# A change to a kernel

A Trainium2 kernel in Tile. Each change is traced through the code before it is run; then its result is given, and at the end why.

## The reference

~~~python
import jax, jax.numpy as jnp
from jax import lax
import numpy as np
D_MODEL = 1024
BATCH = 1
SEQ = 512
DEPTH = 1
GRID_W = 64
EPS = 1e-6
NEG_INF = -1e30
NA_HEADS = 8
NA_HEAD_DIM = 64
NA_WIN_H = 8
NA_WIN_W = 16
NA_QBLOCK_W = 16
NA_BAND_W = NA_QBLOCK_W + NA_WIN_W
NA_WIDTH = NA_HEADS * NA_HEAD_DIM
MLA_HEADS = 8
MLA_QK_NOPE = 64
MLA_QK_ROPE = 32
MLA_V_DIM = 64
MLA_Q_LORA = 256
MLA_KV_LORA = 128
MLA_QBLOCK = 128
MLA_WIDTH = MLA_HEADS * MLA_V_DIM
ROPE_THETA = 10000.0
MIX_WIDTH = NA_WIDTH + MLA_WIDTH
D_IN = 3 * NA_WIDTH + MLA_Q_LORA + MLA_KV_LORA + MLA_QK_ROPE
D_FF = 2816
kernel_name = "hybrid_na_mla_macaron_block"
def rms_norm(x, g):
    xf = x.astype(jnp.float32)
    y = xf * lax.rsqrt(jnp.mean(xf * xf, axis=-1, keepdims=True) + EPS)
    return (y * g.astype(jnp.float32)).astype(x.dtype)
def swiglu(h, w_gu, w_down):
    gate, up = jnp.split(h @ w_gu, 2, axis=-1)
    return (jax.nn.silu(gate) * up) @ w_down
def grid_rope_tables(seq):
    t = jnp.arange(seq)
    row = (t // GRID_W).astype(jnp.float32)
    col = (t % GRID_W).astype(jnp.float32)
    n_freq = MLA_QK_ROPE // 4
    inv_freq = 1.0 / (ROPE_THETA ** (jnp.arange(n_freq, dtype=jnp.float32) / n_freq))
    ang = jnp.concatenate([row[:, None] * inv_freq[None, :], col[:, None] * inv_freq[None, :]], axis=-1)
    return jnp.cos(ang), jnp.sin(ang)
def apply_rope(x, cos, sin):
    xf = x.astype(jnp.float32)
    x1, x2 = jnp.split(xf, 2, axis=-1)
    return jnp.concatenate([x1 * cos - x2 * sin, x2 * cos + x1 * sin], axis=-1).astype(x.dtype)
def neighbourhood_attention(q, k, v, rpb):
    B, S, H, D = q.shape
    R = S // GRID_W
    KH = min(NA_WIN_H, R)
    NCB = GRID_W // NA_QBLOCK_W
    rows = jnp.arange(R)
    row_start = jnp.clip(rows - KH // 2, 0, R - KH)
    key_rows = row_start[:, None] + jnp.arange(KH)
    c0 = jnp.arange(NCB) * NA_QBLOCK_W
    band_start = jnp.clip(c0 - NA_WIN_W // 2, 0, GRID_W - NA_BAND_W)
    key_cols = band_start[:, None] + jnp.arange(NA_BAND_W)
    q_cols = c0[:, None] + jnp.arange(NA_QBLOCK_W)
    win_start = jnp.clip(q_cols - NA_WIN_W // 2, 0, GRID_W - NA_WIN_W)
    kc = key_cols[:, None, :]
    col_mask = (kc >= win_start[..., None]) & (kc < win_start[..., None] + NA_WIN_W)
    row_off = key_rows - rows[:, None] + (NA_WIN_H - 1)
    col_off = jnp.clip(kc - q_cols[:, :, None] + (NA_WIN_W - 1), 0, 2 * NA_WIN_W - 2)
    bias = rpb.astype(jnp.float32)[:, row_off[:, None, None, :, None], col_off[None, :, :, None, :]]
    bias = bias.transpose(1, 2, 0, 3, 4, 5)
    bias = jnp.where(col_mask[:, None, :, None, :], bias, NEG_INF)
    qg = q.reshape(B, R, NCB, NA_QBLOCK_W, H, D)
    ridx = key_rows[:, None, :, None]
    cidx = key_cols[None, :, None, :]
    kg = k.reshape(B, R, GRID_W, H, D)[:, ridx, cidx]
    vg = v.reshape(B, R, GRID_W, H, D)[:, ridx, cidx]
    s = jnp.einsum('brnqhd,brnijhd->brnhqij', qg, kg).astype(jnp.float32) * (D ** -0.5)
    s = s + bias[None]
    sh = s.shape
    p = jax.nn.softmax(s.reshape(sh[:-2] + (sh[-2] * sh[-1],)), axis=-1).reshape(sh)
    o = jnp.einsum('brnhqij,brnijhd->brnqhd', p.astype(v.dtype), vg)
    return o.reshape(B, S, H * D)
def latent_attention(c_q, c_kv, k_rope, q_norm_g, w_uq, kv_norm_g, w_ukv, cos, sin):
    B, S, _ = c_q.shape
    H = MLA_HEADS
    q = (rms_norm(c_q, q_norm_g) @ w_uq).reshape(B, S, H, MLA_QK_NOPE + MLA_QK_ROPE)
    q_nope, q_rot = jnp.split(q, [MLA_QK_NOPE], axis=-1)
    kv = (rms_norm(c_kv, kv_norm_g) @ w_ukv).reshape(B, S, H, MLA_QK_NOPE + MLA_V_DIM)
    k_nope, v = jnp.split(kv, [MLA_QK_NOPE], axis=-1)
    q_rot = apply_rope(q_rot, cos[:, None, :], sin[:, None, :])
    k_rot = apply_rope(k_rope, cos, sin)
    scale = (MLA_QK_NOPE + MLA_QK_ROPE) ** -0.5
    nqb = S // MLA_QBLOCK
    def block(args):
        qn, qr = args
        s = (jnp.einsum('bqhd,bkhd->bhqk', qn, k_nope)
             + jnp.einsum('bqhd,bkd->bhqk', qr, k_rot)).astype(jnp.float32) * scale
        p = jax.nn.softmax(s, axis=-1)
        return jnp.einsum('bhqk,bkhd->bqhd', p.astype(v.dtype), v)
    qn_b = q_nope.reshape(B, nqb, MLA_QBLOCK, H, MLA_QK_NOPE).swapaxes(0, 1)
    qr_b = q_rot.reshape(B, nqb, MLA_QBLOCK, H, MLA_QK_ROPE).swapaxes(0, 1)
    o = lax.map(block, (qn_b, qr_b))
    return o.swapaxes(0, 1).reshape(B, S, H * MLA_V_DIM)
def setup_inputs(seed: int = 0) -> dict:
    key = jax.random.key(seed)
    ks = iter(jax.random.split(key, 32))
    def w(shape, fan_in):
        return jax.random.normal(next(ks), shape, jnp.float32) * (fan_in ** -0.5)
    def gain(n):
        return 1.0 + 0.05 * jax.random.normal(next(ks), (DEPTH, n), jnp.float32)
    L = DEPTH
    return {
        "x": jax.random.normal(next(ks), (BATCH, SEQ, D_MODEL), jnp.float32),
        "ffn1_pre_g": gain(D_MODEL),
        "ffn1_w_gu": w((L, D_MODEL, 2 * D_FF), D_MODEL),
        "ffn1_w_down": w((L, D_FF, D_MODEL), D_FF),
        "ffn1_post_g": gain(D_MODEL),
        "mix_pre_g": gain(D_MODEL),
        "w_in": w((L, D_MODEL, D_IN), D_MODEL),
        "na_rpb": 0.1 * jax.random.normal(next(ks), (L, NA_HEADS, 2 * NA_WIN_H - 1, 2 * NA_WIN_W - 1), jnp.float32),
        "mla_q_norm_g": gain(MLA_Q_LORA),
        "mla_w_uq": w((L, MLA_Q_LORA, MLA_HEADS * (MLA_QK_NOPE + MLA_QK_ROPE)), MLA_Q_LORA),
        "mla_kv_norm_g": gain(MLA_KV_LORA),
        "mla_w_ukv": w((L, MLA_KV_LORA, MLA_HEADS * (MLA_QK_NOPE + MLA_V_DIM)), MLA_KV_LORA),
        "na_out_norm_g": gain(NA_WIDTH),
        "mla_out_norm_g": gain(MLA_WIDTH),
        "w_out": w((L, MIX_WIDTH, D_MODEL), MIX_WIDTH),
        "mix_post_g": gain(D_MODEL),
        "ffn2_pre_g": gain(D_MODEL),
        "ffn2_w_gu": w((L, D_MODEL, 2 * D_FF), D_MODEL),
        "ffn2_w_down": w((L, D_FF, D_MODEL), D_FF),
        "ffn2_post_g": gain(D_MODEL),
    }
def reference(x, ffn1_pre_g, ffn1_w_gu, ffn1_w_down, ffn1_post_g, mix_pre_g, w_in, na_rpb,
              mla_q_norm_g, mla_w_uq, mla_kv_norm_g, mla_w_ukv, na_out_norm_g, mla_out_norm_g,
              w_out, mix_post_g, ffn2_pre_g, ffn2_w_gu, ffn2_w_down, ffn2_post_g):
    B, S, _ = x.shape
    cos, sin = grid_rope_tables(S)
    split_at = [NA_WIDTH, 2 * NA_WIDTH, 3 * NA_WIDTH,
                3 * NA_WIDTH + MLA_Q_LORA, 3 * NA_WIDTH + MLA_Q_LORA + MLA_KV_LORA]
    h = x
    for l in range(DEPTH):
        f = swiglu(rms_norm(h, ffn1_pre_g[l]), ffn1_w_gu[l], ffn1_w_down[l])
        h = h + 0.5 * rms_norm(f, ffn1_post_g[l])
        z = rms_norm(h, mix_pre_g[l]) @ w_in[l]
        q_na, k_na, v_na, c_q, c_kv, k_rope = jnp.split(z, split_at, axis=-1)
        hs = (B, S, NA_HEADS, NA_HEAD_DIM)
        o_na = neighbourhood_attention(q_na.reshape(hs), k_na.reshape(hs), v_na.reshape(hs), na_rpb[l])
        o_mla = latent_attention(c_q, c_kv, k_rope, mla_q_norm_g[l], mla_w_uq[l],
                                 mla_kv_norm_g[l], mla_w_ukv[l], cos, sin)
        mixed = jnp.concatenate([rms_norm(o_na, na_out_norm_g[l]),
                                 rms_norm(o_mla, mla_out_norm_g[l])], axis=-1) @ w_out[l]
        h = h + rms_norm(mixed, mix_post_g[l])
        f = swiglu(rms_norm(h, ffn2_pre_g[l]), ffn2_w_gu[l], ffn2_w_down[l])
        h = h + 0.5 * rms_norm(f, ffn2_post_g[l])
    return h
_drawn_inputs = setup_inputs
def setup_inputs(seed=0):
    import zlib
    import numpy as np
    out = dict(_drawn_inputs(seed))
    spreads = {}
    factors = {'ffn2_post_g': 3.595}
    for name, (base, spread) in spreads.items():
        noise = np.random.default_rng([zlib.crc32(name.encode()), seed]).standard_normal(out[name].shape)
        drawn = base * np.exp(spread * noise) if base else spread * noise
        out[name] = __import__('jax').numpy.asarray(drawn.astype(out[name].dtype))
    for name, factor in factors.items():
        out[name] = (out[name] * factor).astype(out[name].dtype)
    return out
~~~

## The kernel

This version passes the check below.

~~~python
import math
from contextlib import ExitStack
import numpy as np
import concourse.bass as bass
import concourse.tile as tile
from concourse import mybir
from concourse._compat import with_exitstack
F32 = mybir.dt.float32
F32R = mybir.dt.float32r
AF = mybir.ActivationFunctionType
ALU = mybir.AluOpType
AX = mybir.AxisListType
P = 128
D = 1024
S = 512
NT = S // P
KD = D // P
FF = 2816
NFC = FF // P
GW = 64
GR = 8
EPS = 1e-6
NH = 8
TAIL = 4
NA_K0 = (0, 0, 128, 256)
NA_K1 = (256, 384, 512, 512)
PT_OFF = (0, 256, 640, 1024)
PT_Q0 = (0, 0, 128, 256)
PT_Q1 = (256, 384, 512, 512)
class Arena:
    def __init__(self, t, size):
        self.t = t
        self.free = [(0, size)]
        self.used = {}
    def get(self, n, top=False):
        for i, (a, b) in reversed(list(enumerate(self.free))) if top else enumerate(self.free):
            if b - a >= n:
                self.free[i] = (a, b - n) if top else (a + n, b)
                a = b - n if top else a
                self.used[a] = n
                return a, self.t[:, a : a + n]
        raise MemoryError(f"arena: {n} of {self.free}")
    def put(self, a):
        n = self.used.pop(a)
        spans = sorted(self.free + [(a, a + n)])
        out = []
        for lo, hi in spans:
            if lo == hi:
                continue
            if out and out[-1][1] == lo:
                out[-1] = (out[-1][0], hi)
            else:
                out.append((lo, hi))
        self.free = out
class Ring:
    def __init__(self, items):
        self.items = items
        self.i = 0
    def get(self):
        r = self.items[self.i % len(self.items)]
        self.i += 1
        return r
def r_(ap):
    return ap.bitcast(F32R)
@with_exitstack
def hybrid_block(ctx, tc, A, out):
    nc = tc.nc
    ACT, DVE, POOL, PE = nc.scalar, nc.vector, nc.gpsimd, nc.tensor
    NCOL, N32 = 53184, 13824
    sb = ctx.enter_context(tc.tile_pool(name="sb", bufs=1))
    pp = ctx.enter_context(tc.tile_pool(name="pp", bufs=1, space=bass.MemoryType.PSUM))
    dp = ctx.enter_context(tc.tile_pool(name="dp", bufs=1, space=bass.MemoryType.DRAM))
    m32 = Arena(sb.tile([P, N32], F32, name="m32"), N32)
    mem = Arena(sb.tile([P, NCOL - N32], F32R, name="memr").bitcast(F32), NCOL - N32)
    psum = pp.tile([P, 8 * 512], F32, name="psum")
    h1 = dp.tile([S, D], F32, name="h1")
    def bank(i, n=512):
        return psum[:, i * 512 : i * 512 + n]
    def new(n):
        return m32.get(n)[1]
    ident = new(P)
    mask = new(896)
    tbl = mask[:, :S]
    tokt = new(NT * 64).rearrange("p (n c) -> p n c", n=NT)
    gout = new(8)
    ones = new(2)
    ssums = new(16)
    nhalf = new(1)
    stat = Ring([new(8) for _ in range(24)])
    raws = Ring([new(1024) for _ in range(3)])
    his = Ring([mem.get(1024)[1] for _ in range(4)])
    los = Ring([mem.get(1024)[1] for _ in range(4)])
    tmps = Ring([new(1024) for _ in range(3)])
    gbs = Ring([new(1024) for _ in range(2)])
    h = [new(1024) for _ in range(NT)]
    xT_at, xT = mem.get(2 * KD * S)
    xTh = xT[:, : KD * S].rearrange("p (k t) -> p k t", k=KD)
    xTl = xT[:, KD * S :].rearrange("p (k t) -> p k t", k=KD)
    nc.sync.dma_start(ident, A["ident"])
    DVE.memset(nhalf, -0.5)
    DVE.memset(ones, 1.0)
    def load_g(name, n=1024):
        t = gbs.get()
        v = A[name]
        nc.sync.dma_start(t[:, :n], bass.AP(tensor=v.tensor, offset=v.offset, ap=[[0, P], [1, n]]))
        return t
    def split(dst_hi, dst_lo, src):
        ACT.copy(r_(dst_hi), src)
        DVE.tensor_tensor(r_(dst_lo), src, dst_hi, ALU.subtract)
    def load_w(src, n=1024):
        raw = raws.get()[:, :n]
        nc.sync.dma_start(raw, src)
        hi, lo = his.get()[:, :n], los.get()[:, :n]
        split(hi, lo, raw)
        return hi, lo
    def mm(ps, a, b, start, stop):
        PE.matmul(ps, r_(a), r_(b), start=start, stop=stop, skip_group_check=True)
    def mm3(ps, a, b, start, stop):
        mm(ps, a[0], b[0], start, False)
        mm(ps, a[0], b[1], False, False)
        mm(ps, a[1], b[0], False, stop)
    def rstd(ms):
        r = stat.get()[:, 0:1]
        POOL.tensor_tensor(r, ms, nhalf, ALU.pow)
        return r
    def row_rms(src, scratch, scale, eps):
        s = stat.get()
        ACT.activation(scratch, src, AF.Square, scale=scale, accum_out=s[:, 0:1])
        DVE.tensor_scalar(s[:, 1:2], s[:, 0:1], eps, None, ALU.add)
        return rstd(s[:, 1:2])
    def norm_T(n, g, banks):
        t = tmps.get()
        r = row_rms(h[n], t, 1.0 / 32, EPS)
        DVE.scalar_tensor_tensor(t, h[n], r, g, ALU.mult, ALU.mult)
        for hf in range(2):
            b = bank(banks[hf])
            for k in range(4):
                kk = hf * 4 + k
                PE.transpose(b[:, k * P : (k + 1) * P], t[:, kk * P : (kk + 1) * P], ident)
            bv = b.rearrange("p (k t) -> p k t", k=4)
            dh = xTh[:, hf * 4 : hf * 4 + 4, n * P : (n + 1) * P]
            dl = xTl[:, hf * 4 : hf * 4 + 4, n * P : (n + 1) * P]
            split(dh, dl, bv)
    def ffn(w_gu, w_dn, gpost, on_tile, cold):
        blocks = [mem.get(1024) for _ in range(NFC)]
        gT = [(b[1][:, :512], b[1][:, 512:]) for b in blocks]
        def gate_up(cs, halves):
            ws = {}
            for c in cs:
                for u in range(2):
                    hi, lo = load_w(w_gu[2 * c + u])
                    ws[c, u] = (hi.rearrange("p (k j) -> p k j", k=KD), lo.rearrange("p (k j) -> p k j", k=KD))
            pb = {(c, u): bank((2 * c + u) % 4) for c in cs for u in range(2)}
            w = S // halves
            for hf in range(halves):
                t = slice(hf * w, (hf + 1) * w)
                for c in cs:
                    for u in range(2):
                        wh, wl = ws[c, u]
                        for k in range(KD):
                            mm3(pb[c, u][:, t], (wh[:, k, :], wl[:, k, :]), (xTh[:, k, t], xTl[:, k, t]),
                                k == 0 and hf == 0, k == KD - 1 and hf == halves - 1)
            for c in cs:
                tm = tmps.get()
                sil, g = tm[:, :512], tm[:, 512:]
                ACT.activation(sil, pb[c, 0], AF.Silu)
                DVE.tensor_tensor(g, pb[c, 1], sil, ALU.mult)
                split(gT[c][0], gT[c][1], g)
        gate_up((0, 1), 2)
        for c in range(2, NFC):
            gate_up((c,), 1)
        def down(c, n, w, first, last):
            t = slice(n * P, (n + 1) * P)
            for (a, b) in ((0, 0), (0, 1), (1, 0)):
                for hf in range(2):
                    mm(bank(2 * n + hf), gT[c][a][:, t], w[b][:, hf * 512 : hf * 512 + 512],
                       first and a + b == 0, last and a == 1)
        order = (2, 3, 0, 1)
        for c in range(NFC - TAIL):
            w = load_w(w_dn[c * P : (c + 1) * P, :])
            for n in (order if c == 0 else range(NT)):
                down(c, n, w, c == 0, False)
        ws = [load_w(w_dn[c * P : (c + 1) * P, :]) for c in range(NFC - TAIL, NFC)]
        g = load_g(gpost)
        for n in range(NT):
            for i, c in enumerate(range(NFC - TAIL, NFC)):
                down(c, n, ws[i], False, i == TAIL - 1)
            f = psum[:, 2 * n * 512 : (2 * n + 2) * 512]
            t = tmps.get()
            r = row_rms(f, t, 1.0 / 16, 4 * EPS)
            DVE.scalar_tensor_tensor(t, f, r, g, ALU.mult, ALU.mult)
            DVE.tensor_tensor(h[n], h[n], t, ALU.add)
            on_tile(n)
        for a, _ in blocks:
            mem.put(a)
    def tok_rows(v, n):
        return bass.AP(tensor=v.tensor, offset=v.offset + n * 16 * D, ap=[[D, 16], [GW * D, GR], [1, D]])
    for n in range(NT):
        nc.sync.dma_start(h[n], tok_rows(A["x"], n))
    g = load_g("ffn1_pre_g")
    for n in range(NT):
        norm_T(n, g, (4 + 2 * (n % 2), 5 + 2 * (n % 2)))
    gm = []
    def after1(n):
        if n == 0:
            gm.append(load_g("mix_pre_g"))
        nc.sync.dma_start(h1[n * P : (n + 1) * P, :], h[n])
        norm_T(n, gm[0], (2 * n, 2 * n + 1))
    ffn(A["ffn1_w_gu"], A["ffn1_w_down"], "ffn1_post_g", after1, True)
    scb, trb, pob, prb = Ring([0, 1]), Ring([2, 3]), Ring([4, 5]), Ring([6, 7])
    def nb():
        return prb.get()
    V_at, V = mem.get(NT * 2 * 768)
    V = V.rearrange("p (n a c) -> p n a c", n=NT, a=2)
    def zero_v():
        for n in range(NT):
            for a in range(2):
                DVE.memset(V[:, n, a, :].rearrange("p (j c) -> p j c", j=4)[:, :, 64:128], 0.0)
    def put_v(n, ps):
        src = ps.rearrange("p (j e d) -> p j e d", j=4, e=2)
        dst = [V[:, n, a, :].rearrange("p (j e d) -> p j e d", j=4, e=3)[:, :, 0:3:2, :] for a in range(2)]
        split(dst[0], dst[1], src)
    def v_win(n, a, j, e):
        c = 192 * j + 64 * e
        return V[:, n, a, c : c + P]
    zero_v()
    wv = [load_w(A["w_v"][u]) for u in range(4)]
    for n in range(NT):
        ps = bank(2 * n)
        for k in range(KD):
            w = [a.rearrange("p (k c) -> p k c", k=2)[:, k % 2, :] for a in wv[k // 2]]
            t = slice(n * P, (n + 1) * P)
            mm3(ps, (xTh[:, k, t], xTl[:, k, t]), w, k == 0, k == KD - 1)
        put_v(n, ps)
    nc.sync.dma_start(mask, A["mask"])
    nc.sync.dma_start(tokt.rearrange("p n c -> p (n c)"), A["tokt"])
    nc.sync.dma_start(gout, A["g_o"])
    qk = {}
    def qk_pair(j):
        at, m = mem.get(6 * 512)
        t6 = [m[:, i * 512 : (i + 1) * 512] for i in range(6)]
        qk[j] = (at, [(t6[0], t6[2], t6[3]), (t6[1], t6[4], t6[5])])
        for u in range(2):
            wh, wl = (a.rearrange("p (k c) -> p k c", k=KD) for a in load_w(A["w_qk"][2 * j + u]))
            ps = bank(nb())
            for k in range(KD):
                mm3(ps, (wh[:, k, :], wl[:, k, :]), (xTh[:, k, :], xTl[:, k, :]), k == 0, k == KD - 1)
            for e in range(2):
                q, kh, kl = qk[j][1][e]
                src = ps[e * 64 : e * 64 + 64, :]
                a, b = e * 64, 64 - e * 64
                if u == 0:
                    ACT.activation(r_(q[a : a + 64]), src, AF.Copy, scale=-0.125)
                    DVE.scalar_tensor_tensor(r_(q[b : b + 64]), src, -0.125, q[a : a + 64], ALU.mult, ALU.subtract)
                else:
                    ACT.copy(r_(kh[a : a + 64]), src)
                    DVE.tensor_tensor(r_(kl[a : a + 64]), src, kh[a : a + 64], ALU.subtract)
                    POOL.tensor_copy(r_(kh[b : b + 64]), kh[a : a + 64])
                    POOL.tensor_copy(r_(kl[b : b + 64]), kl[a : a + 64])
    oT = {}
    oA_at, oA = mem.get(4096, True)
    ssum = {}
    def put_o(j, ps):
        if j < 4:
            at, m = None, oA[:, j * 1024 : (j + 1) * 1024]
        else:
            at, m = mem.get(1024)
        oT[j] = (at, m[:, :512], m[:, 512:])
        hi, lo = m[:, :512], m[:, 512:]
        ACT.activation(r_(hi), ps, AF.Copy, scale=gout[:, j : j + 1])
        DVE.scalar_tensor_tensor(r_(lo), ps, gout[:, j : j + 1], hi, ALU.mult, ALU.subtract)
        sq = half.get()
        ACT.activation(sq, ps, AF.Square)
        b = bank(trb.get(), 8)
        for n in range(NT):
            PE.matmul(b[:, 2 * n : 2 * n + 2], sq[:, n * P : (n + 1) * P], ones, start=True, stop=True,
                      skip_group_check=True)
        if j % 4 == 0:
            ssum[j // 4] = ssums[:, 8 * (j // 4) : 8 * (j // 4) + 8]
            DVE.tensor_copy(ssum[j // 4], b)
        else:
            DVE.tensor_tensor(ssum[j // 4], b, ssum[j // 4], ALU.add)
    def o_rstd(g):
        s = stat.get()
        DVE.tensor_scalar(s, ssum[g], 1.0 / 512, EPS, ALU.mult, ALU.add)
        r = stat.get()
        for n in range(NT):
            POOL.tensor_tensor(r[:, n : n + 1], s[:, 2 * n : 2 * n + 1], nhalf, ALU.pow)
        return r
    def softmax(sc, mn):
        s = stat.get()
        ACT.activation(sc, sc, AF.Exp, bias=mn, scale=-1.0, accum_out=s[:, 0:1])
        DVE.reciprocal(s[:, 1:2], s[:, 0:1])
        DVE.tensor_scalar_mul(sc, sc, s[:, 1:2])
    half = Ring([t[:, i * 512 : (i + 1) * 512] for t in tmps.items for i in range(2)])
    def na_bias(hd):
        tt = half.get()[:, :384].rearrange("p (r c) -> p r c", r=GR)
        v = A["rpb"]
        for kr in range(GR):
            nc.sync.dma_start(tt[:, kr, :], bass.AP(tensor=v.tensor, offset=v.offset + (hd * 15 + kr) * 64,
                                                    ap=[[1, 16], [64, GR], [1, 48]]))
        tm = gbs.get()
        rev = tt[:, ::-1, ::-1].rearrange("p r c -> p c r")
        for o, c0, c1 in ((0, 0, 48), (384, 16, 48), (640, 0, 32)):
            nn = (c1 - c0) * GR
            POOL.tensor_tensor(tm[:, o : o + nn].rearrange("p (c r) -> p c r", r=GR),
                               mask[:, o : o + nn].rearrange("p (c r) -> p c r", r=GR),
                               rev[:, c0:c1, :], ALU.subtract)
        return tm
    def na_pair(j):
        po = bank(pob.get())
        at_qk, heads = qk[j]
        for e in range(2):
            hd = 2 * j + e
            tm = na_bias(hd)
            q, kh, kl = heads[e]
            pt = pts.get()[1]
            ph, pl = pt[:, :1280], pt[:, 1280:]
            for n in range(NT):
                k0, k1 = NA_K0[n], NA_K1[n]
                L = k1 - k0
                ps = bank(scb.get(), L)
                qn = q[:, n * P : (n + 1) * P]
                mm(ps, qn, kh[:, k0:k1], True, False)
                mm(ps, qn, kl[:, k0:k1], False, True)
                sc = half.get()[:, :L]
                s = stat.get()
                o = (384, 0, 0, 640)[n]
                DVE.tensor_tensor_reduce(out=sc, in0=ps, in1=tm[:, o : o + L], scale=1.0, scalar=3.0e38,
                                         op0=ALU.add, op1=ALU.min, accum_out=s[:, 0:1])
                softmax(sc, s[:, 0:1])
                bt = bank(trb.get(), L)
                for i in range(L // P):
                    PE.transpose(bt[:, i * P : (i + 1) * P], sc[:, i * P : (i + 1) * P], ident)
                m0 = k0 // P
                c = PT_OFF[m0] + n * P - PT_Q0[m0]
                nm = L // P
                def sl(x):
                    a = x[:, c : c + P]
                    return bass.AP(tensor=a.tensor, offset=a.offset, ap=[a.ap[0], [256, nm], [1, P]])
                split(sl(ph), sl(pl), bt.rearrange("p (m t) -> p m t", m=nm))
            for m in range(NT):
                w = PT_Q1[m] - PT_Q0[m]
                o = PT_OFF[m]
                pr = (ph[:, o : o + w], pl[:, o : o + w])
                mm3(po[:, PT_Q0[m] : PT_Q1[m]], (v_win(m, 0, j, e), v_win(m, 1, j, e)), pr,
                    e == 0 and m == 0, e == 1 and m == NT - 1)
        mem.put(at_qk)
        put_o(j, po)
    pts = Ring([mem.get(2560) for _ in range(2)])
    qk_pair(0)
    qk_pair(1)
    na_pair(0)
    qk_pair(2)
    na_pair(1)
    qk_pair(3)
    na_pair(2)
    wc = [load_w(A["w_c"][u], 832) for u in range(4)]
    gc = load_g("g_c", 384)
    cb = [t[:, :512] for t in h]
    for n in range(NT):
        ps = bank(nb(), 416)
        for k in range(KD):
            w = [a.rearrange("p (k c) -> p k c", k=2)[:, k % 2, :] for a in wc[k // 2]]
            t = slice(n * P, (n + 1) * P)
            mm3(ps, (xTh[:, k, t], xTl[:, k, t]), w, k == 0, k == KD - 1)
        s = stat.get()
        ACT.activation(half.get()[:, :256], ps[:, :256], AF.Square, scale=1.0 / 16, accum_out=s[:, 0:1])
        ACT.activation(half.get()[:, :128], ps[:, 256:384], AF.Square, accum_out=s[:, 1:2])
        DVE.tensor_scalar(s[:, 2:3], s[:, 0:1], EPS, None, ALU.add)
        DVE.tensor_scalar(s[:, 3:4], s[:, 1:2], 1.0 / 128, EPS, ALU.mult, ALU.add)
        r1, r2 = rstd(s[:, 2:3]), rstd(s[:, 3:4])
        c = cb[n]
        DVE.scalar_tensor_tensor(c[:, 0:256], ps[:, 0:256], r1, gc[:, 0:256], ALU.mult, ALU.mult)
        DVE.scalar_tensor_tensor(c[:, 256:384], ps[:, 256:384], r2, gc[:, 256:384], ALU.mult, ALU.mult)
        tk = tokt[:, n, :]
        DVE.tensor_tensor(c[:, 384:416], ps[:, 384:416], tk[:, 0:32], ALU.mult)
        DVE.tensor_tensor(c[:, 416:432], ps[:, 400:416], tk[:, 32:48], ALU.mult)
        DVE.tensor_tensor(c[:, 432:448], ps[:, 384:400], tk[:, 48:64], ALU.mult)
        DVE.tensor_tensor(c[:, 448:480], c[:, 384:416], c[:, 416:448], ALU.add)
        DVE.tensor_tensor(c[:, 480:512], c[:, 384:416], c[:, 416:448], ALU.add)
    na_pair(3)
    for a, _ in pts.items:
        mem.put(a)
    mem.put(V_at)
    mem.put(xT_at)
    cT = [mem.get(1024, i != 2) for i in range(4)]
    cTh = [m[:, :512] for _, m in cT]
    cTl = [m[:, 512:] for _, m in cT]
    for n in range(NT):
        b = bank(nb())
        for i in range(4):
            PE.transpose(b[:, i * P : (i + 1) * P], cb[n][:, i * P : (i + 1) * P], ident)
        t = slice(n * P, (n + 1) * P)
        for i in range(4):
            split(cTh[i][:, t], cTl[i][:, t], b[:, i * P : (i + 1) * P])
    raw = raws.get()
    nc.sync.dma_start(raw, A["w_ukv"])
    ukv = [x.get().rearrange("p (u h c) -> p u h c", u=2, h=NH) for x in (his, los)]
    split(ukv[0], ukv[1], raw.rearrange("p (h u c) -> p u h c", u=2, h=NH))
    ukv = [a.rearrange("p u h c -> p u (h c)") for a in ukv]
    V_at, V = mem.get(NT * 2 * 768)
    V = V.rearrange("p (n a c) -> p n a c", n=NT, a=2)
    zero_v()
    for n in range(NT):
        ps = bank(nb())
        t = slice(n * P, (n + 1) * P)
        mm3(ps, (cTh[2][:, t], cTl[2][:, t]), [a[:, 1, :] for a in ukv], True, True)
        put_v(n, ps)
    nc.sync.dma_start(tbl, A["tbl"])
    Q = {}
    K = {}
    for u in range(2):
        raw = raws.get()[:, :768]
        nc.sync.dma_start(raw, A["w_uq"][u])
        raw = raw.rearrange("p (k h c) -> p k h c", k=2, h=4)
        hi, lo = (x.get().rearrange("p (k h c) -> p k h c", k=2, h=4) for x in (his, los))
        for k in range(2):
            split(hi[:, k, :, 0:96], lo[:, k, :, 0:96], raw[:, k])
            split(hi[:, k, :, 96:112], lo[:, k, :, 96:112], raw[:, k, :, 80:96])
            split(hi[:, k, :, 112:128], lo[:, k, :, 112:128], raw[:, k, :, 64:80])
        for i in range(4):
            hd = 4 * u + i
            ps = bank(nb())
            for k in range(2):
                mm3(ps, (hi[:, k, i, :], lo[:, k, i, :]), (cTh[k], cTl[k]), k == 0, k == 1)
            at, q = mem.get(1024)
            Q[hd] = (at, q[:, :512], q[:, 512:])
            t = half.get()
            DVE.tensor_tensor(t, ps, tbl, ALU.mult)
            split(q[:, :512], q[:, 512:], t)
    mem.put(cT[0][0])
    mem.put(cT[1][0])
    kbuf = [mem.get(1024) for _ in range(3)]
    for _, b in kbuf:
        ACT.copy(r_(b[64:128, :512]), cTh[3][64:128, :])
        DVE.tensor_copy(r_(b[64:128, 512:]), cTl[3][64:128, :])
    def k_pair(j):
        ps = bank(nb())
        w = [a[:, 0, j * P : (j + 1) * P] for a in ukv]
        mm3(ps, w, (cTh[2], cTl[2]), True, True)
        for e in range(2):
            b = kbuf[(2 * j + e) % len(kbuf)][1]
            split(b[0:64, :512], b[0:64, 512:], ps[e * 64 : e * 64 + 64, :])
    def mla_pair(j):
        po = bank(pob.get())
        k_pair(j)
        for e in range(2):
            hd = 2 * j + e
            b = kbuf[hd % len(kbuf)][1]
            kt = (b[:, :512], b[:, 512:])
            at_q, qh, ql = Q[hd]
            ph, pl = (x[1].rearrange("p (m t) -> p m t", m=NT) for x in pts.get())
            for n in range(NT):
                t = slice(n * P, (n + 1) * P)
                ps = bank(scb.get())
                mm3(ps, (qh[:, t], ql[:, t]), kt, True, True)
                s = stat.get()
                DVE.tensor_reduce(s[:, 0:1], ps, AX.X, ALU.min)
                sc = half.get()
                ACT.activation(sc, ps, AF.Exp, bias=s[:, 0:1], scale=-1.0, accum_out=s[:, 1:2])
                DVE.reciprocal(s[:, 2:3], s[:, 1:2])
                DVE.tensor_scalar_mul(sc, sc, s[:, 2:3])
                bt = bank(trb.get())
                for m in range(NT):
                    PE.transpose(bt[:, m * P : (m + 1) * P], sc[:, m * P : (m + 1) * P], ident)
                split(ph[:, :, t], pl[:, :, t], bt.rearrange("p (m t) -> p m t", m=NT))
            for m in range(NT):
                mm3(po, (v_win(m, 0, j, e), v_win(m, 1, j, e)), (ph[:, m, :], pl[:, m, :]),
                    e == 0 and m == 0, e == 1 and m == NT - 1)
            mem.put(at_q)
        put_o(4 + j, po)
    mem.put(cT[3][0])
    pts = Ring([(mem.get(2048), mem.get(2048)) for _ in range(2)])
    for j in range(4):
        mla_pair(j)
    for a, b in pts.items:
        mem.put(a[0])
        mem.put(b[0])
    rA = o_rstd(0)
    rB = o_rstd(1)
    mem.put(V_at)
    mem.put(cT[2][0])
    for a, _ in kbuf:
        mem.put(a)
    xT_at, xT = mem.get(2 * KD * S)
    xTh = xT[:, : KD * S].rearrange("p (k t) -> p k t", k=KD)
    xTl = xT[:, KD * S :].rearrange("p (k t) -> p k t", k=KD)
    wo = {}
    for g in range(2):
        for j in range(4):
            wo[j] = load_w(A["w_out"][4 * g + j])
        if g == 1:
            gp, gn = load_g("mix_post_g"), load_g("ffn2_pre_g")
        for n in range(NT):
            t = slice(n * P, (n + 1) * P)
            ps = psum[:, 2 * n * 512 : (2 * n + 2) * 512]
            for j in range(4):
                _, oh, ol = oT[4 * g + j]
                for hf in range(2):
                    c = slice(hf * 512, hf * 512 + 512)
                    mm3(ps[:, c], (oh[:, t], ol[:, t]), (wo[j][0][:, c], wo[j][1][:, c]), j == 0, j == 3)
            if g == 0:
                ACT.activation(h[n], ps, AF.Copy, scale=rA[:, n : n + 1])
            else:
                hr = raws.get()
                nc.sync.dma_start(hr, h1[n * P : (n + 1) * P, :])
                mx = h[n]
                DVE.scalar_tensor_tensor(mx, ps, rB[:, n : n + 1], mx, ALU.mult, ALU.add)
                t2 = tmps.get()
                r = row_rms(mx, t2, 1.0 / 32, EPS)
                DVE.scalar_tensor_tensor(t2, mx, r, gp, ALU.mult, ALU.mult)
                DVE.tensor_tensor(mx, hr, t2, ALU.add)
                norm_T(n, gn, (2 * n, 2 * n + 1))
    mem.put(oA_at)
    for j in range(4, 8):
        mem.put(oT[j][0])
    def after2(n):
        nc.sync.dma_start(tok_rows(out, n), h[n])
    ffn(A["ffn2_w_gu"], A["ffn2_w_down"], "ffn2_post_g", after2, False)
def _tables():
    c = np.arange(S) // GR
    r = np.arange(S) % GR
    inv = (1.0 / (np.float32(10000.0) ** (np.arange(8, dtype=np.float32) / np.float32(8)))).astype(np.float32)
    ang = np.concatenate([r[:, None].astype(np.float32) * inv, c[:, None].astype(np.float32) * inv], -1)
    cos = np.cos(ang.astype(np.float64))
    sin = np.sin(ang.astype(np.float64))
    scale = -(96.0 ** -0.5)
    tbl = np.empty((P, S), np.float64)
    tbl[:64] = scale
    tbl[64:80] = tbl[80:96] = scale * cos.T
    tbl[96:112] = -scale * sin.T
    tbl[112:128] = scale * sin.T
    tok = np.concatenate([cos, cos, -sin, sin], -1).reshape(NT, P, 64).transpose(1, 0, 2)
    ci = np.arange(P) // GR
    def mask(qc0, kc0, ncol):
        qc = qc0 + ci
        ws = np.clip(qc - 8, 0, GW - 16)
        kc = kc0 + np.arange(ncol)
        bad = (kc[None] < ws[:, None]) | (kc[None] >= ws[:, None] + 16)
        return np.repeat(np.where(bad, 1e30, 0.0), GR, axis=1)
    m = np.concatenate([mask(16, 0, 48), mask(0, 0, 32), mask(48, 32, 32)], -1)
    f = lambda a: np.ascontiguousarray(a, dtype=np.float32)
    return {"ident": f(np.eye(P)), "tbl": f(tbl), "tokt": f(tok.reshape(P, NT * 64)), "mask": f(m)}
def _layout(inputs):
    a = {k: np.asarray(v) for k, v in inputs.items()}
    d = {"x": a["x"].reshape(S, D)}
    for n in ("ffn1", "ffn2"):
        w = a[n + "_w_gu"].reshape(KD, P, 2, NFC, P)
        d[n + "_w_gu"] = w.transpose(3, 2, 1, 0, 4).reshape(2 * NFC, P, 1024)
        d[n + "_w_down"] = a[n + "_w_down"].reshape(FF, D)
    for n in ("ffn1_pre_g", "ffn1_post_g", "mix_pre_g", "mix_post_g", "ffn2_pre_g", "ffn2_post_g"):
        d[n] = a[n].reshape(1, D)
    w = a["w_in"].reshape(KD, P, 1952)
    qk = w[:, :, :1024].reshape(KD, P, 2, 4, P)
    d["w_qk"] = qk.transpose(3, 2, 1, 0, 4).reshape(8, P, 1024)
    d["w_v"] = w[:, :, 1024:1536].reshape(4, 2, P, 512).transpose(0, 2, 1, 3).reshape(4, P, 1024)
    d["w_c"] = w[:, :, 1536:].reshape(4, 2, P, 416).transpose(0, 2, 1, 3).reshape(4, P, 832)
    rp = np.zeros((NH, 15, 64), np.float32)
    rp[:, :, 16:47] = a["na_rpb"][0][:, ::-1, ::-1]
    d["rpb"] = rp
    d["g_c"] = np.concatenate([a["mla_q_norm_g"], a["mla_kv_norm_g"]], -1).reshape(1, 384)
    d["w_uq"] = a["mla_w_uq"].reshape(2, P, 2, 384).transpose(2, 1, 0, 3).reshape(2, P, 768)
    d["w_ukv"] = a["mla_w_ukv"].reshape(P, 1024)
    d["g_o"] = np.concatenate([a["na_out_norm_g"], a["mla_out_norm_g"]], -1).reshape(8, P).T
    d["w_out"] = a["w_out"].reshape(8, P, 1024)
    d.update(_tables())
    return {k: np.ascontiguousarray(v) for k, v in d.items()}
def kernel(**inputs):
    import concourse.bacc as bacc
    from concourse.bass_utils import run_bass_kernel_spmd
    nc = bacc.Bacc("TRN2", target_bir_lowering=False, num_devices=1)
    arrays, aps = {}, {}
    for name, a in _layout(inputs).items():
        arrays["in_" + name] = a
        aps[name] = nc.dram_tensor("in_" + name, a.shape, mybir.dt.from_np(a.dtype), kind="ExternalInput").ap()
    out = nc.dram_tensor("out_0", (S, D), F32, kind="ExternalOutput").ap()
    with tile.TileContext(nc) as tc:
        hybrid_block(tc, aps, out)
    r = run_bass_kernel_spmd(nc, [arrays], core_ids=[0])
    return np.asarray(r.results[0]["out_0"]).reshape(1, S, D)
~~~

## The check

Each version is built for the chip and then run in the instruction-level simulator with its race detector on. The run must end, and the outputs must be finite and agree with the reference within bounds. A version can fail by a data race, a semaphore race, a deadlock, NaN or inf, wrong values, a read of memory that it has not written, or a refusal by the build. The simulator fills memory that was never written with NaN and refuses most reads of bytes that still belong to an earlier tile. Tile gives a tile its slot at its first write; tiles of one tag take their slots in the order in which the code first writes them, while other ready work may be reordered; a deadlock over slots is found when the kernel is built. The race detector takes semaphore waits and drains, with what follows from them, as order. Queue order serves between TensorE's matmuls and transposes, except in the row-tile case below; on another engine it does not order a compute instruction's write after an earlier compute instruction's read, whatever the distance. It also counts as data races, when nothing orders them, two engines on one PSUM bank and 32-partition quadrant, reads included; two matmuls from different row tiles of one tiling mode into one bank and quadrant; and two Pool instructions in which different Q7 cores both read or both write the same 16 partitions, the cores being counted from each operand's start partition. A wait on an engine's compute instruction covers its earlier compute instructions. Most reads of SBUF or PSUM bytes last written under another tensor's name are refused, padding included.

## Change 1, to the kernel above

~~~diff
--- before.py
+++ after.py
@@ -255,7 +255,7 @@
                 else:
                     ACT.copy(r_(kh[a : a + 64]), src)
                     DVE.tensor_tensor(r_(kl[a : a + 64]), src, kh[a : a + 64], ALU.subtract)
-                    POOL.tensor_copy(r_(kh[b : b + 64]), kh[a : a + 64])
+                    ACT.copy(r_(kh[b : b + 64]), src)
                     POOL.tensor_copy(r_(kl[b : b + 64]), kl[a : a + 64])
     oT = {}
     oA_at, oA = mem.get(4096, True)
@@ -307,12 +307,16 @@
                                mask[:, o : o + nn].rearrange("p (c r) -> p c r", r=GR),
                                rev[:, c0:c1, :], ALU.subtract)
         return tm
+    tms = {}
     def na_pair(j):
         po = bank(pob.get())
         at_qk, heads = qk[j]
         for e in range(2):
             hd = 2 * j + e
-            tm = na_bias(hd)
+            for x in (hd, hd + 1):
+                if x < NH and x not in tms:
+                    tms[x] = na_bias(x)
+            tm = tms[hd]
             q, kh, kl = heads[e]
             pt = pts.get()[1]
             ph, pl = pt[:, :1280], pt[:, 1280:]
~~~

### Trace

1. The diff has two places.
 - Hunk 1, in `qk_pair`, the `u == 1` branch: the upper/lower copy of `kh` comes from ScalarE reading PSUM `src` rather than from Pool reading `kh[a : a + 64]`. It touches the `prb` bank 7 and `kh[b : b + 64]`.
 - Hunk 2, in `na_pair`: a dictionary `tms` holds bias tables, and each head calls `na_bias` for itself if missing and for `hd + 1`. It touches `gbs` (two slots of 1024), `half` (six slots of 512), the `rpb` loads and three Pool subtractions per call.

2. Hunk 1, legality. For e = 0, `src` is PSUM partitions 0-63 and the output is SBUF partitions 64-127; for e = 1 it is 64-127 to 0-63. ScalarE may read PSUM and write SBUF, and `k_pair` already does `split(b[0:64, :512], ...)` from `ps[64:128]`, whose first half is `ACT.copy`. Is the value the same? `kh[a]` is `src` rounded to float32r by `ACT.copy`, and the new line rounds the same `src` with the same instruction, so both halves agree. `kl[b]` is still copied from `kl[a]`.

3. Hunk 1, order. Could ScalarE and VectorE meet on one bank and quadrant? The `DVE.tensor_tensor` reads `src` for `kl[a]`, and the new copy reads the same quadrants. The dependencies are tracked per bank between two engines, and the copy and subtraction ahead of it share that bank in the same way, so the accesses are serialised. The bank's next matmul group has one more reader to wait for, which is tracked too. Every byte of `kh` is still written before `mm(ps, qn, kh[:, k0:k1], ...)`. This hunk closes.

4. Hunk 2, the scratch `tt`. Two calls at head 0 take two of the six `half` slots. Each `tt` is read by its three Pool instructions before any later `half.get()` in program order can return that slot, and later writers wait on those reads. All Pool operands there start at partition 0, so each core stays on its own 16 partitions. No fault here.

5. Hunk 2, the `gbs` slots. `Ring.get` returns `items[i % 2]`, so the count of calls decides the slot:
 - i = 0: `ffn1_pre_g`, slot 0; i = 1: `ffn1_post_g`, slot 1; i = 2: `mix_pre_g`, slot 0.
 - `na_pair(0)`, head 0: tables 0 (i = 3, slot 1) and 1 (i = 4, slot 0). Head 0 reads slot 1.
 - Head 1: table 2 (i = 5, slot 1), reads slot 0. Table 0 is no longer needed.
 - Head 2: table 3 (i = 6, slot 0), reads slot 1. Head 3: table 4 (i = 7, slot 1), reads slot 0.
 - Head 4: table 5 (i = 8, slot 0), reads slot 1. Head 5: table 6 (i = 9, slot 1), reads slot 0.
 Up to here the table in use and the prefetched one alternate correctly.

6. Does anything else draw from `gbs` while table 6 is live? Between `na_pair(2)` and `na_pair(3)` stands `gc = load_g("g_c", 384)`, and `load_g` calls `gbs.get()`. That is i = 10, slot 0. Table 5 there is finished with, so `gc` itself is sound, and its readers come before `na_pair(3)`.

7. `na_pair(3)`, e = 0, head 6. The loop visits x = 6, present in `tms`, and x = 7, missing: `na_bias(7)` takes i = 11, slot 1. Slot 1 holds table 6, which no score has read yet. The three subtractions overwrite columns 0-895, the whole of the table. Then `tm = tms[6]` names slot 1, and every `tensor_tensor_reduce` of head 6 adds the table of head 7. Head 7 then reads `tms[7]`, the right data.

8. Is this seen as a race or a stale read? The overwrite comes before head 6's reads in program order, and the Pool writes are ordered before the VectorE reads as an ordinary dependency. The bytes are written and finite under the same tile `m32`. Nothing but the numbers changes.

9. Size of the error. `na_rpb` is 0.1 times a normal draw per head, so two heads' biases differ by about 0.14 per logit. Head 6's attention output moves by roughly a tenth or more; it is one of sixteen heads feeding `w_out`, so `mixed` moves by about 3 %, and the second FFN, whose post gain is scaled by 3.595, carries this on. The kernel keeps hi/lo split products throughout, far finer than a shift of percents. The bounds themselves are not printed.

10. Forecast: hunk 1 holds. The prefetch is certain, on every schedule, to give head 6 the bias of head 7, because `load_g("g_c", 384)` shifts the two-slot ring by one. Finite wrong values are expected; the only doubt is the width of the unprinted bounds.

Verdict before the run: it gives wrong values (chance of passing: 5 in 100).

### Result

The version gave wrong values.

~~~text
output 0 (1, 512, 1024): relative error 2.827e-02 (under 2e-2 is asked for); farthest at (0, 222, 234): -1.44004225730896 for -2.217329978942871
~~~

## Trying a fix

Steps 6 and 7 found it: `load_g("g_c", 384)` shifts the two-slot ring, so head 6 reads head 7's bias. The relative error of 2.827e-02 against 2e-2 fits. Choosing each table's slot by head parity keeps the prefetch; m32 has no room for a third table.

~~~diff
--- before.py
+++ after.py
@@ -300,5 +300,5 @@
             nc.sync.dma_start(tt[:, kr, :], bass.AP(tensor=v.tensor, offset=v.offset + (hd * 15 + kr) * 64,
                                                     ap=[[1, 16], [64, GR], [1, 48]]))
-        tm = gbs.get()
+        tm = gbs.items[hd % 2]
         rev = tt[:, ::-1, ::-1].rearrange("p r c -> p c r")
         for o, c0, c1 in ((0, 0, 48), (384, 16, 48), (640, 0, 32)):
~~~

Neighbouring heads now always hold opposite slots. With the tables off the counter, `load_g("g_c", 384)` is call i = 3 and takes slot 1, where table 5 is finished and table 7 comes later; table 6 sits untouched in slot 0. The three remaining gain loads take slots 0, 1, 0 after their last readers. No space is added. The remaining risk is a second fault hidden behind the wrong values, which looks small. Chance of passing: 95 in 100.

The patched version passed the check.

The run confirms that fixing each table's slot by head parity removes the wrong values; the patched version was not run on a chip. The patch cures the fault and keeps the prefetch. Table 7 waits for the readers of `gc`, which now shares its slot. Loading `g_c` outside the ring, in the half of an `h` tile that `cb` leaves free, would also do. Hunk 1 passed only together with the rest.

## Why change 1 failed

An entry of a rotating buffer lives only until the ring returns to its slot, and `get` in `Ring` counts the calls of every user, not those of one stream. Before the change each head built its table just before reading it, so one table was live at a time and a stray `load_g` could take the other slot unharmed.

A chip would be harmed too: the overwrite stands in program order, so Tile's dependencies enforce it (not run on a chip).

The trace in hindsight. The forecast was right. Step 7 decided it, with the counts of steps 5 and 6, and a recount agrees. The result settles the one open doubt, the unprinted bound. Step 9's "about 3 %" for `mixed` was a rough estimate and not a derivation of the reported error. The failing run reported wrong values only, which fits step 3's closing of the first hunk; the patched version keeps `ACT.copy(r_(kh[b : b + 64]), src)`.

To carry over. When a change makes a rotating buffer's entry live longer, such as a table prefetched one head ahead, count every `get` on that ring between the write and the last read, including those by unrelated callers like `load_g`.
